# A change to a kernel

A Trainium2 kernel in raw Bass. Each change is traced through the code before it is run; then its result is given, and at the end why.

## The inputs

From the reference program:

~~~python
D_MODEL = 1024
BATCH = 1
SEQ = 256
DEPTH = 2
HEAD_DIM = 64
GROUP_HEADS = 4
GROUP_WIDTH = GROUP_HEADS * HEAD_DIM
N_GROUPS = 4
D_MIX = N_GROUPS * GROUP_WIDTH
NSA_HEADS = GROUP_HEADS
GDN_HEADS = GROUP_HEADS
MLSTM_HEADS = GROUP_HEADS
CMP_STRIDE = 16
CMP_BLOCK = 2 * CMP_STRIDE
CMP_HIDDEN = 256
SLC_BLOCK = 64
N_SLC = 16
N_LOCAL_SLC = 2
WINDOW = 512
Q_BLOCK = 128
FORCE = 1e6
N_BUCKETS = 32
MAX_DISTANCE = 128
SC_WIDTH = 3
GDN_CONV = 4
GDN_CHUNK = 64
MLSTM_CHUNK = 64
D_FF = 2816
N_SUBLAYERS = 3
EPS = 1e-6
D_IN = sum(s for _, s in IN_LAYOUT)
N_META = 16
N_EVEN = (DEPTH + 1) // 2
N_ODD = DEPTH // 2
LRU_WIDTH = D_MODEL // 2
LRU_HEADS = 4
LRU_HEAD_DIM = LRU_WIDTH // LRU_HEADS
CONV_WIDTH = 4
LRU_C = 8.0
MLA_HEADS = 8
MLA_NOPE = 64
MLA_ROPE = 32
MLA_V = 64
MLA_Q_RANK = D_MODEL // 4
MLA_KV_RANK = D_MODEL // 8
ATTN_BLOCK = 128
EVEN_IN = 2 * LRU_WIDTH + MLA_Q_RANK + MLA_KV_RANK + MLA_ROPE
EVEN_MIX = LRU_WIDTH + MLA_HEADS * MLA_V
RET_HEADS = 4
def setup_inputs(seed=0):
    out = dict(first_inputs(seed))
    for name, value in second_inputs(seed + 1).items():
        if name != "x":
            out[name + "_2"] = value
    return out
def setup_inputs(seed=0):
    import zlib
    import numpy as np
    out = dict(_drawn_inputs(seed))
    spreads = {}
    factors = {'norm_g': 3.759,
     'b_in': 3.134,
     'q_norm_g': 8.0,
     'k_norm_g': 8.0,
     'cmp_pos': 2.871,
     'gdn_A_log': 3.621,
     'gdn_norm_g': 8.0,
     'mlstm_norm_g': 8.0,
     'mix_norm_g': 7.314,
     'ev_conv_b_2': 3.943,
     'ev_b_rg_a_2': 47.018,
     'ev_b_rg_x_2': 26.474,
     'ev_q_norm_g_2': 8.0,
     'ev_kv_norm_g_2': 8.0}
    for name, (base, spread) in spreads.items():
        noise = np.random.default_rng([zlib.crc32(name.encode()), seed]).standard_normal(out[name].shape)
        drawn = base * np.exp(spread * noise) if base else spread * noise
        out[name] = jnp.asarray(drawn.astype(out[name].dtype))
    for name, factor in factors.items():
        out[name] = (out[name] * factor).astype(out[name].dtype)
    return out
~~~

## The kernel

This version passes the check below. Parts that the changes do not touch are left out, as marked.

~~~python
from collections import defaultdict
from contextlib import ExitStack
import numpy as np
import concourse.bass as bass
from concourse import mybir
F32 = mybir.dt.float32
ACT = mybir.ActivationFunctionType
ALU = mybir.AluOpType
AX = mybir.AxisListType
MUL, ADD, SUB, MAX, MIN = ALU.mult, ALU.add, ALU.subtract, ALU.max, ALU.min
P = 128
D = 1024
KD = D // P
T = 256
NMETA = 16
TA = T + NMETA
NL = 2
DH = 64
NH = 4
DFF = 2816
FT = DFF // P
CB = 8
R = 11
RM = 6
# ... lines 25 to 47 left out
ADA_CHUNKS = 24 * KD // CB
# ... lines 49 to 57 left out
    at, o = {}, 0
    for n, w in widths:
        at[n] = (o, o + w)
# ... lines 61 to 119 left out
def blocks_m(w, width=4):
    k, n = w.shape
    g = n // (width * P)
    return w.reshape(k // P, P, g, width, P).transpose(2, 0, 3, 1, 4).reshape(-1, P, P)
def to_chunks(blocks):
    n = blocks.shape[0] // CB
    return blocks.reshape(n, CB, P, P).transpose(0, 2, 1, 3).reshape(n, P, CB * P)
# ... lines 127 to 129 left out
def layout_layer(i, l):
# ... lines 131 to 134 left out
    parts = [
        blocks_t(pair_up(i["ffn1_w13"][l])), blocks_t(i["ffn1_w2"][l]),
        w_in[:4 * KD], blocks_m(tok), w_in[4 * KD:6 * KD],
        cmp_w.reshape(32, P, 2, P).transpose(0, 2, 1, 3).reshape(64, P, P),
        w_in[6 * KD:],
        blocks_t(i["w_out"][l]),
# ... lines 141 to 148 stand in the diff
        lo, hi = LAYER_PARAMS[name]
        out[:a.shape[0], lo:hi] = a.reshape(a.shape[0], -1)
    twice = lambda a: np.concatenate([a, a], 0)
# ... lines 152 to 176 left out
N2 = TA - NMETA
# ... lines 178 to 246 left out
def bc(ap, axis, n):
    u = ap.unsqueeze(axis)
    shape = list(u.shape)
    shape[axis] = n
    return u.broadcast_to(shape)
class Ring:
# ... lines 253 to 262 left out
    def after(self, mm, signal=None):
# ... lines 264 to 273 left out
    def flush(self):
        while self.spent:
            self.pe.drain().then_inc(self.free[self.spent.pop(0)], 1)
# ... lines 277 to 290 left out
def build_program(nc, io, at, names):
    wstream, params, consts_d, xT_d, table_d, out_d, scratch, wstream2, tables2_d, decay_d, meta_d, mod_stream = (
        io[n] for n in ("wstream", "params", "consts", "xT", "table", "out", "scratch", "wstream2", "tables2",
                        "decay", "metaT", "mod_stream"))
    with ExitStack() as ctx:
# ... lines 296 to 302 left out
        xT = sb("xT", [P, KD, TA])
        hT = sb("hT", [P, KD, TA])
        mod = sb("mod", [P, 3, 24])
        csil = sb("csil", [P, KD])
        small = sb("small", [P, 1200])
        arena = sb("arena", [P, ARENA])
        bank = [ctx.enter_context(nc.psum_tensor(f"bank{b}", [P, 512], F32)) for b in range(8)]
        def K(name, lo=0, hi=None):
            a, b = CONSTS[name]
            return cst[:, a + lo:(b if hi is None else a + hi)]
# ... lines 313 to 328 left out
        A = Carve(arena, 0, ARENA)
        hT_flat = hT[:, :, :].rearrange("p a b -> p (a b)")
        bias = A(NH, 400)
# ... lines 332 to 352 left out
        xsq = prB
# ... lines 354 to 379 left out
        S = A(4, 65)
# ... lines 381 to 414 left out
        yE = M2(KD, TA)
# ... lines 416 to 425 left out
        ret, gr = M2(16, N2), M2(16, N2)
        sqr = Carve(arena, M2.o, ARENA)
        M3 = Carve(hT_flat, 0, KD * TA)
        xsq2 = M3(KD, TA)
# ... lines 430 to 432 left out
        lnr = M4(TA)
# ... lines 434 to 439 left out
        ALL, REAL = slice(0, TA), slice(NMETA, TA)
# ... lines 441 to 446 left out
        acc_act = [sem(f"acc_full_for_scalar{b}") for b in range(2)]
# ... lines 448 to 450 left out
        tensor_done, vector_done, scalar_done = sem("tensor_done"), sem("vector_done"), sem("scalar_done")
        consts_in, x_in, params_in, table_in = sem("consts_in"), sem("x_in"), sem("params_in"), sem("table_in")
        spill, back, out_done = sem("bias_spilled"), sem("bias_back"), sem("out_done")
# ... lines 454 to 462 left out
        def _(sp):
            sp.dma_start(cst[:, :], consts_d).then_inc(consts_in, 16)
            sp.dma_start(table33[0:33, :], table_d).then_inc(table_in, 16)
            sp.dma_start(xT[:, :, NMETA:TA], xT_d).then_inc(x_in, 16)
            sp.dma_start(xT[:, :, 0:NMETA], meta_d).then_inc(meta_in, 16)
# ... lines 468 to 481 left out
                load(s, TURNS2 * R + s, wstream2)
# ... lines 483 to 493 stand in the diff
            W = Ring(pe, ring, landed, free)
# ... lines 495 to 501 left out
            def dense(out, rhs, kn, signal=None):
                for k in range(kn):
                    mm = pe.matmul(out, W.block(), rhs(k), start=k == 0, stop=k == kn - 1,
                                   skip_group_check=True)
                    W.after(mm, signal if k == kn - 1 else None)
                return mm
            def ada_sum(s, q):
                pe.wait_ge(vector_done, at[f"v_ada{s}_{q}"])
                for j in range(KD):
                    mm = pe.matmul(bank[7][:, q * KD + j:q * KD + j + 1], ada_acc[q % 2][:, j * P:(j + 1) * P],
                                   K("ones")[:, 0:1], start=True, stop=True)
# ... lines 513 to 529 stand in the diff
                pe.sem_clear(hid_done)
                for m in range(KD):
# ... lines 532 to 542 stand in the diff
                return slice(64 * (h % 2), 64 * (h % 2) + 64)
            def project(tiles):
# ... lines 545 to 552 stand in the diff
                for k in range(KD):
                    w = W.block(4)
                    for tt in range(2):
                        mm = pe.matmul(bank[tt][:, 0:NTC], hT[:, k, NMETA + tt * P:NMETA + (tt + 1) * P],
# ... lines 557 to 562 left out
            def compress():
# ... lines 564 to 569 left out
                t(pe.drain().then_inc(tensor_done, 1), "t_hidr")
# ... lines 571 to 671 left out
                t(pe.matmul(bank[b][:, 0:T], K("ones"), sq[:, src0 + 1, :], start=False, stop=True).then_inc(tensor_done, 1),
                  f"t_ssm{which}")
            def recurrent():
# ... lines 675 to 805 left out
                for c in range(4):
                    tt, hf = divmod(c, 2)
# ... lines 808 to 855 left out
            def out_proj():
                pe.wait_ge(vector_done, at["v_y"])
                for m in range(KD):
                    b = m % 2
                    claim(b)
                    dense(bank[b][:, 0:T], lambda k: yT[:, k, :], KD, acc_dve[b])
                W.flush()
            pe.wait_ge(consts_in, 16)
            pe.wait_ge(table_in, 16)
            for h in range(NH):
# ... lines 866 to 882 stand in the diff
                nsa()
                project((18, 19))
# ... lines 885 to 889 left out
                adaln(2)
                ffn(2)
                W.skip(LAYER_SLOTS - LAYER_CHUNKS)
# ... lines 893 to 911 stand in the diff
                def hidden(count):
# ... lines 913 to 919 stand in the diff
                hidden(F2 % R)
                pe.wait_ge(hid_done, F2 // R + 1)
                pe.sem_clear(hid_done)
                for m in range(KD):
# ... lines 924 to 929 stand in the diff
                    b = m % 2
                    claim(b)
                    dense(bank[b][:, 0:TA], x_of(ALL), KD, acc_act[b])
                W.flush()
                pe.wait_ge(scalar_done, at["s_sqp"])
                pe.matmul(bank[2][:, 0:TA], K("ones"), xsq2[:, 0, :], start=True, stop=False)
                pe.matmul(bank[2][:, 0:TA], K("ones"), xsq2[:, 1, :], start=False, stop=True)
                t(pe.matmul(bank[3][:, 0:TA], K("ones"), xsq2[:, 2, :], start=True, stop=True).then_inc(tensor_done, 1), "t_ssp")
                pe.wait_ge(vector_done, at["v_xc"])
                for n in range(8):
# ... lines 940 to 946 left out
                    t(pe.drain().then_inc(tensor_done, 1), f"t_rg{n}")
# ... lines 948 to 997 left out
            def value_product(h):
# ... lines 999 to 1003 left out
                vh = slice(h * DH, h * DH + DH)
                pe.matmul(o[:, 16:TA], v2[:, 1, vh], PTb[:, h % 2, 0:256], start=True, stop=False,
                          skip_group_check=True)
                pe.matmul(o[:, 144:TA], v2[:, 2, vh], PTb[:, h % 2, 256:384], start=False, stop=False,
# ... lines 1008 to 1018 stand in the diff
                    b = m % 2
# ... lines 1020 to 1026 stand in the diff
                    if g >= 2:
                        pe.wait_ge(scalar_done, at[f"s_vr{g - 2}"])
                    for k in range(KD):
                        w = W.block(4)
# ... lines 1031 to 1034 left out
                    t(pe.drain().then_inc(tensor_done, 1), f"t_vr{g}")
# ... lines 1036 to 1057 left out
                for h in range(NH):
                    pe.wait_ge(vector_done, at[f"v_sr{h}"])
                    for m in range(4):
                        b = 2 + m
                        if h:
                            pe.wait_ge(scalar_done, at[f"s_ret{h - 1}_{m}"])
# ... lines 1064 to 1071 left out
                        t(pe.matmul(o, vr[0:16, 0, vc_], sr[0:16, h, 0:N2], start=False, stop=True,
                                    skip_group_check=True).then_inc(tensor_done, 1), f"t_ret{h}_{m}")
# ... lines 1074 to 1077 left out
                    for m in range(4):
                        mm = pe.matmul(bank[b][:, 0:N2], K("ones"), sqh[:, m, :], start=m == 0, stop=m == 3)
                    t(mm.then_inc(tensor_done, 1), f"t_ssr{h}")
                pe.wait_ge(vector_done, at["v_yr"])
# ... lines 1082 to 1093 stand in the diff
        @block.scalar
        def _(act):
            s = Steps(names)
            half_ = lambda h: slice(64 * (h % 2), 64 * (h % 2) + 64)
            def take(b):
                act.wait_ge(acc_act[b], 1)
                act.sem_clear(acc_act[b])
            def inv_sqrt(dst, src, scale, eps, name_ln=None, name=None):
# ... lines 1102 to 1116 stand in the diff
                    act.wait_ge(vector_done, at[f"v_hm{i}_{k}"])
                    h = hT[:, k, NMETA:TA]
                    s(act.activation(h, h, ACT.Identity, bias=mod[:, i, k:k + 1]).then_inc(scalar_done, 1), f"s_h{i}_{k}")
            def load_modulation(l, i, c):
                act.wait_ge(mod_free[c % RM], 1)
                act.sem_clear(mod_free[c % RM])
                act.dma_start(mod_ring[:, c % RM, :], mod_stream[l * (3 * ADA_CHUNKS) + (i * ADA_CHUNKS + c)])\
                    .then_inc(mod_landed[c % RM], 16)
            def ffn():
                with act.Fori(0, 2):
                    for j in range(FT // 2):
                        b = j % 2
                        take(b)
                        act.activation(sil[:, b, :], bank[b][:, 0:T], ACT.Silu).then_inc(silu_done[b], 1)
# ... lines 1131 to 1195 left out
            def recurrent(l):
# ... lines 1197 to 1239 left out
                for n in range(2):
                    act.wait_ge(tensor_done, at[f"t_ot{n}"])
                    s(act.activation(OT[:, 2 * n:2 * n + 2, :], bank[5 + n][:, :], ACT.Copy).then_inc(scalar_done, 1))
                    s(act.activation(OTsq[:, 2 * n:2 * n + 2, :], bank[5 + n][:, :], ACT.Square).then_inc(scalar_done, 1),
                      "s_sq_o" if n else None)
                act.wait_ge(tensor_done, at["t_ss_o"])
                for n in range(2):
                    s(act.activation(rstd[:, 2 * n:2 * n + 2, :], bank[2 + n][:, :], ACT.Ln, bias=K("eps"),
                                     scale=1.0 / DH).then_inc(scalar_done, 1))
# ... lines 1249 to 1271 stand in the diff
                adaln(1, 0)
                project(l, range(4))
                nsa(l)
# ... lines 1275 to 1280 stand in the diff
            act.wait_ge(params_in, 16)
            act.wait_ge(meta_in, 16)
            s(act.drain().then_inc(scalar_done, 1), "s_b2_in")
# ... lines 1284 to 1293 stand in the diff
                    x = xT[:, k, tok_]
                    s(act.activation(x, x, ACT.Identity, bias=TB2(name, 8 * l + k, 8 * l + k + 1)).then_inc(scalar_done, 1), f"s_x{i}_{k}")
            def mlp(i):
                n = TA if i == 0 else N2
# ... lines 1298 to 1305 left out
            def even_mixer():
                dsts = [recp[:, m, 3:3 + TA] for m in range(4)] + [gate2[:, m, :] for m in range(4)] + \
                    [pq[:, 0, :], pq[:, 1, :], pkv[:, 0, :], kpe[:, 0, :], kpe[:, 1, :]]
                for m in range(NEV):
# ... lines 1310 to 1312 left out
                    if m in (3, 12):
                        s(act.drain().then_inc(scalar_done, 1), f"s_ev{m}")
                s(act.activation(xsq2[:, 0:2, :], pq, ACT.Square).then_inc(scalar_done, 1))
                s(act.activation(xsq2[:, 2, :], pkv[:, 0, :], ACT.Square).then_inc(scalar_done, 1), "s_sqp")
# ... lines 1317 to 1325 left out
                for n in range(8):
                    b = (4, 5, 6, 7, 2, 3, 4, 5)[n]
                    act.wait_ge(tensor_done, at[f"t_rg{n}"])
                    s(act.activation((rg, ig)[n // 4][:, n % 4, :], bank[b][:, 0:TA], ACT.Sigmoid,
                                     bias=TB2(("b_a", "b_x")[n // 4], n % 4, n % 4 + 1)).then_inc(scalar_done, 1), f"s_rg{n}")
# ... lines 1331 to 1369 left out
            def odd_mixer():
                for m in range(16):
# ... lines 1372 to 1377 left out
                    if m in (7, 15):
                        s(act.drain().then_inc(scalar_done, 1), f"s_od{m}")
# ... lines 1380 to 1385 left out
                for m in range(16):
                    b = m % 2
                    take(b)
                    act.activation(gr[:, m, :], bank[b][:, 0:N2], ACT.Silu).then_inc(acc_free[b], 1)
                s(act.drain().then_inc(scalar_done, 1), "s_gr")
                for h in range(NH):
                    for m in range(4):
                        act.wait_ge(tensor_done, at[f"t_ret{h}_{m}"])
                        if h and m == 0:
                            act.wait_ge(tensor_done, at[f"t_ssr{h - 1}"])
                        s(act.activation(sqh[:, m, :], bank[2 + m][:, 0:N2], ACT.Square).then_inc(scalar_done, 1))
                        s(act.activation(ret[:, 4 * h + m, :], bank[2 + m][:, 0:N2], ACT.Copy).then_inc(scalar_done, 1), f"s_ret{h}_{m}")
                    act.wait_ge(tensor_done, at[f"t_ssr{h}"])
                    inv_sqrt(rsr[:, h, :], bank[6 + h % 2][:, 0:N2], 1.0 / 512, K("eps2"), None, f"s_rsr{h}")
# ... lines 1400 to 1406 stand in the diff
            layer_norm(2)
# ... lines 1408 to 1410 left out
            act.dma_start(out_d, xT[:, :, NMETA:TA]).then_inc(out_done, 16)
            act.wait_ge(out_done, 16)
        @block.vector
        def _(dve):
            v = Steps(names)
            tt_, ts_, stt = dve.tensor_tensor, dve.tensor_scalar, dve.scalar_tensor_tensor
# ... lines 1417 to 1419 left out
            def open_mod_ring():
                for s in range(RM):
                    dve.sem_inc(mod_free[s], 1)
            def ada_chunk(i, c):
                q, k = divmod(c, KD)
                slot = c % RM
                dve.wait_ge(mod_landed[slot], 16)
                dve.sem_clear(mod_landed[slot])
                if c == 2 * KD:
                    dve.wait_ge(tensor_done, at[f"t_ada{i}_0"])
                if k == 0:
                    v(ts_(ada_acc[q % 2], mod_ring[:, slot, :], csil[:, 0:1], None, MUL).then_inc(vector_done, 1))
                else:
                    v(stt(ada_acc[q % 2], mod_ring[:, slot, :], csil[:, k:k + 1], ada_acc[q % 2], MUL, ADD)
                      .then_inc(vector_done, 1), f"v_ada{i}_{q}" if k == KD - 1 else None)
                dve.wait_ge(vector_done, v.n)
# ... lines 1436 to 1442 stand in the diff
                v(stt(m[:, 8:16], m[:, 8:16], 1.0, LP("norm_g", 8 * i, 8 * i + 8), ADD, MUL).then_inc(vector_done, 1))
# ... lines 1444 to 1446 left out
            def adaln(i):
                dve.wait_ge(scalar_done, at[f"s_rs{i}"])
                for k in range(KD):
                    v(stt(hT[:, k, NMETA:TA], xT[:, k, NMETA:TA], mod[:, i, 8 + k:9 + k], rstd[:, 0, :], MUL, MUL).then_inc(vector_done, 1),
                      f"v_hm{i}_{k}")
            def residual(i, tiles=range(KD)):
                for m in tiles:
                    b = m % 2
# ... lines 1455 to 1462 stand in the diff
                        b = j % 2
                        dve.wait_ge(silu_done[b], 1)
                        dve.sem_clear(silu_done[b])
# ... lines 1466 to 1479 stand in the diff
                    take(b)
                    tt_(tok[:, b, :], bank[b][:, 0:NTC], LP("bias_t"), ADD).then_inc(acc_free[b], 1)
                v(dve.drain().then_inc(vector_done, 1), "v_tok")
            def nsa():
                dve.wait_ge(scalar_done, at["s_pr3"])
                win = prA[:, TC, :].rearrange("p (n j) -> p j n", j=16)
                for g in range(2):
                    r, cols = slice(64 * g, 64 * g + 64), slice(NCMP * g, NCMP * (g + 1))
                    v(dve.memset(cmp_in[r, :, NCMP * (1 - g):NCMP * (2 - g)], 0.0).then_inc(vector_done, 1))
                    for hf in range(2):
                        v(tt_(cmp_in[r, 16 * hf:16 * hf + 16, cols], win[r, :, hf:hf + 15],
                              bc(LP("pos", 16 * hf, 16 * hf + 16)[r], 2, 15), ADD).then_inc(vector_done, 1),
# ... lines 1492 to 1494 left out
                v(stt(prA[:, 0:2, :], prA[:, 0:2, :], LP("q_g"), rstd[:, 0:2, :], MUL, MUL).then_inc(vector_done, 1))
                v(stt(prA[:, 2, :], prA[:, 2, :], LP("k_g"), rstd[:, 2, :], MUL, MUL).then_inc(vector_done, 1), "v_kn")
# ... lines 1497 to 1500 left out
                for c in range(ADA_CHUNKS // 2, ADA_CHUNKS):
                    ada_chunk(2, c)
                modulation(2)
# ... lines 1504 to 1509 stand in the diff
                          bank[2 + hp][:, :].rearrange("p (a b j) -> p a b j", a=2, b=2),
                          bc(bias[:, hp::2, P:2 * P], 1, 2), ADD).then_inc(vector_done, 1), f"v_lg{hp}")
                for u, b in ((2, 4), (3, 5), (4, 6), (5, 2)):
                    hp = u % 2
                    dve.wait_ge(tensor_done, at[f"t_lg{u}"])
                    v(tt_(L[:, u, :].rearrange("p (b j) -> p b j", b=2),
                          bank[b][:, :].rearrange("p (b j) -> p b j", b=2), bias[:, hp::2, 0:T], ADD).then_inc(vector_done, 1), f"v_lg{u}")
# ... lines 1517 to 1519 left out
                for n, (mx, r) in enumerate(((mx0, rows[0]), (mx1, rows[1]))):
                    v(dve.tensor_reduce(mx, r, AX.X, MAX).then_inc(vector_done, 1))
                    dve.wait_ge(vector_done, v.n)
                    v(tt_(r, r, bc(mx, 2, r.shape[2]), SUB).then_inc(vector_done, 1), f"v_sub{n}")
                for hp in range(2):
                    dve.wait_ge(tensor_done, at[f"t_lgc{hp}"])
                    for t_ in range(2):
                        a0 = 159 - P * t_
                        v(tt_(Lc[:, t_, hp::2, 0:15],
                              bank[3 + hp][:, t_ * 32:t_ * 32 + 32].rearrange("p (b n) -> p b n", b=2)[:, :, 0:15],
                              bias[:, hp::2, a0:a0 + 225:16], ADD).then_inc(vector_done, 1))
# ... lines 1531 to 1595 left out
            def recurrent():
# ... lines 1597 to 1626 left out
                for c in range(4):
                    t_, hf = divmod(c, 2)
# ... lines 1629 to 1712 left out
                for c in range(4):
                    t_, hf = divmod(c, 2)
# ... lines 1715 to 1749 left out
                for t_ in range(2):
                    v(tt_(O[:, t_, 4:8, :].rearrange("p (g a) d -> p a g d", a=2), Ot[:, t_, :, 2:4, 0:DH],
                          bc(den[:, t_], 3, DH), MUL).then_inc(vector_done, 1), "v_O" if t_ else None)
# ... lines 1753 to 1757 left out
                v(stt(yT[:, 4:6, :], OT[:, 0:2, :], LP("gdn_g"), rstd[:, 0:2, :], MUL, MUL).then_inc(vector_done, 1))
                v(stt(yT[:, 6:8, :], OT[:, 2:4, :], LP("mlstm_g"), rstd[:, 2:4, :], MUL, MUL).then_inc(vector_done, 1))
# ... lines 1760 to 1763 left out
            dve.memset(mcar[:, 0, :], 0.0)
            dve.memset(coef[:, 4:8], 1.0)
# ... lines 1766 to 1780 stand in the diff
                open_mod_ring()
                for c in range(ADA_CHUNKS // 2):
                    ada_chunk(2, c)
# ... lines 1784 to 1794 left out
            dve.wait_ge(scalar_done, at["s_b2_in"])
            def layer_norm(i):
# ... lines 1797 to 1804 stand in the diff
                    x = xT[:, k, tok_]
                    v(stt(x, x, TB2(name, 8 * l + k, 8 * l + k + 1), lnr[:, 0:n], MUL, MUL).then_inc(vector_done, 1), f"v_ln{i}_{k}")
            def residual2(i):
                tok_ = ALL if i < 2 else REAL
                n = tok_.stop - tok_.start
                for m in range(KD):
                    b = m % 2
# ... lines 1812 to 1818 stand in the diff
                    for j in range(count):
                        b = j % 2
# ... lines 1821 to 1823 left out
                    dve.drain().then_inc(hid_done, 1)
# ... lines 1825 to 1827 left out
            def rope(x, sw, tmp, cos, sin):
                n = x.shape[1]
                v(tt_(tmp, sw, bc(sin, 1, n), MUL).then_inc(vector_done, 1))
                v(tt_(x, x, bc(cos, 1, n), MUL).then_inc(vector_done, 1))
                dve.wait_ge(vector_done, v.n)
                v(tt_(x, x, tmp, ADD).then_inc(vector_done, 1))
            def even_mixer():
                lam = TB2("lam")
                v(stt(spa, lam, -1.0, lam, MUL, MAX).then_inc(vector_done, 1), "v_spa")
# ... lines 1837 to 1932 left out
            def odd_mixer():
# ... lines 1934 to 1945 left out
                for h in range(NH):
# ... lines 1947 to 1950 left out
                    v(tt_(r, r, bc(rsr[:, h, :], 1, 4), MUL).then_inc(vector_done, 1), "v_yr" if h == NH - 1 else None)
# ... lines 1952 to 1963 left out
def kernel(**inputs):
    import concourse.bacc as bacc
    from concourse.bass_utils import run_bass_kernel_spmd as run
# ... lines 1967 to 1973 stand in the diff
        "table": np.concatenate([i["t5_table"], np.full((1, NH), -BIG, np.float32)]),
        "wstream2": layout_block2(i),
        "tables2": layout_tables2(i),
        "decay": decay_table(),
        "metaT": np.ascontiguousarray(i["meta_tokens_2"].T.reshape(KD, P, NMETA).transpose(1, 0, 2)),
    }
    def program(at, names):
        nc = bacc.Bacc("TRN2", target_bir_lowering=False, num_devices=1)
        io = {n: nc.dram_tensor(f"in_{n}", a.shape, F32, kind="ExternalInput").ap() for n, a in arrays.items()}
        io["scratch"] = nc.dram_tensor("scratch", (NH, P, 512), F32).ap()
        io["out"] = nc.dram_tensor("out_y", (P, KD, T), F32, kind="ExternalOutput").ap()
# ... lines 1985 to 1991 left out
~~~

## The check

Each version is built for the chip and then run in the instruction-level simulator with its race detector on. The run must end, and the outputs must be finite and agree with the reference within bounds. A version can fail by a data race, a semaphore race, a deadlock, NaN or inf, wrong values, a read of memory that it has not written, or a refusal by the build. The simulator fills memory that was never written with NaN and refuses most reads of bytes that still belong to an earlier tile.

## Change 1, to the kernel above

~~~diff
--- before.py
+++ after.py
@@ -141,8 +141,9 @@
         blocks_t(pair_up(i["ffn2_w13"][l])), blocks_t(i["ffn2_w2"][l]),
         np.zeros(((LAYER_SLOTS - LAYER_CHUNKS) * CB, P, P), np.float32)]
     return to_chunks(np.concatenate(parts))
-def layout_modulation(i, l):
-    return to_chunks(blocks_m(i["ada_w"][l], CB))
+def layout_modulation(i):
+    chunks = [to_chunks(blocks_m(i["ada_w"][l], CB)) for l in range(NL)]
+    return np.concatenate(chunks + [chunks[0][:ADA_CHUNKS]])
 def layout_layer_params(i, l):
     out = np.zeros((P, NLP), np.float32)
     def put(name, a):
@@ -483,11 +484,17 @@
         @block.gpsimd
         def _(pool):
             for l in range(NL + 1):
+                if l == 1:
+                    pool.wait_ge(back, 16)
                 pool.wait_ge(layer_done, 3)
                 for s in (layer_done, tensor_done, vector_done, scalar_done, params_in):
                     pool.sem_clear(s)
                 for e in ("tensor", "vector", "scalar"):
                     pool.sem_inc(go[e], 1)
+                if l == 0:
+                    pool.wait_ge(spill, 16)
+                    pool.dma_start(bias, bass.AP(scratch.tensor, 128, [[511, P], [P * 512, NH], [1, 400]]))\
+                        .then_inc(back, 16)
         @block.tensor
         def _(pe):
             t = Steps(names)
@@ -513,17 +520,20 @@
                 t(mm.then_inc(tensor_done, 1), f"t_ada{s}_{q}")
             def adaln(s):
                 for k in range(KD):
-                    pe.wait_ge(scalar_done, at[f"s_sq{s}_{k // 4}"])
+                    pe.wait_ge(scalar_done, at[f"s_sq{s}_{k // 2}"])
                     mm = pe.matmul(bank[6][:, 0:T], K("ones"), xsq[:, k, :], start=k == 0, stop=k == KD - 1)
                 t(mm.then_inc(tensor_done, 1), f"t_ss{s}")
+            def first_h(s):
+                def tile(k):
+                    pe.wait_ge(scalar_done, at[f"s_h{s}_{k}"])
+                    return hT[:, k, NMETA:TA]
+                return tile
             def ffn(s):
-                for k in range(KD):
-                    pe.wait_ge(scalar_done, at[f"s_h{s}_{k}"])
                 with pe.Fori(0, 2) as turn:
                     for j in range(FT // 2):
                         b = j % 2
                         claim(b)
-                        dense(bank[b][:, 0:T], lambda k: hT[:, k, NMETA:TA], KD)
+                        dense(bank[b][:, 0:T], first_h(s) if j == 0 else lambda k: hT[:, k, NMETA:TA], KD)
                         dense(bank[b][:, T:2 * T], lambda k: hT[:, k, NMETA:TA], KD, acc_act[b])
                     W.flush()
                 pe.wait_ge(hid_done, 2)
@@ -532,11 +542,10 @@
                     b = m % 2
                     claim(b)
                     dense(bank[b][:, 0:T], lambda k: hid[:, k, :], FT, acc_dve[b])
-                    if s == 0 and m in (3, 6):
-                        ada_sum(1, m // 4)
+                    if m in (3, 6):
+                        ada_sum(s + 1, m // 4)
                 W.flush()
-                if s == 0:
-                    ada_sum(1, 2)
+                ada_sum(s + 1, 2)
             def norm_sum(name, b, lhs, src, n, w8=None):
                 t(pe.matmul(bank[b][:, 0:n], lhs, src, start=True, stop=True).then_inc(tensor_done, 1), name)
             def half(h):
@@ -545,8 +554,7 @@
                 for m in tiles:
                     b = m % 2
                     claim(b)
-                    dense(bank[b][:, 0:T], lambda k: hT[:, k, NMETA:TA], KD, acc_act[b])
-                W.flush()
+                    dense(bank[b][:, 0:T], first_h(1) if m == 0 else lambda k: hT[:, k, NMETA:TA], KD, acc_act[b])
             def project_tokens():
                 claim(0)
                 claim(1)
@@ -866,17 +874,15 @@
                 mm = pe.matmul(bank[2 + h][:, :], table33[0:33, h:h + 1].broadcast_to([33, P]), K("buckets")[0:33, :],
                                start=True, stop=True)
             t(mm.then_inc(tensor_done, 1), "t_table")
+            for q in range(3):
+                ada_sum("first", q)
             next_layer(pe, "tensor")
             with pe.Fori(0, NL):
                 t.n = 0
                 pe.wait_ge(params_in, 16)
                 adaln(0)
-                for q in range(3):
-                    ada_sum(0, q)
                 ffn(0)
                 adaln(1)
-                for k in range(KD):
-                    pe.wait_ge(scalar_done, at[f"s_h1_{k}"])
                 project(range(4))
                 ada_sum(2, 0)
                 project_tokens()
@@ -893,19 +899,27 @@
                 next_layer(pe, "tensor")
             t.n = 0
             x_of = lambda tok_: (lambda k: xT[:, k, tok_])
+            def feature_sum(i, pair):
+                tok_ = ALL if i < 2 else REAL
+                pe.wait_ge(vector_done, at[f"v_b{i}_{pair}"])
+                for k in (2 * pair, 2 * pair + 1):
+                    mm = pe.matmul(bank[7][:, 0:tok_.stop - tok_.start], K("ones"), xT[:, k, tok_], start=k == 0,
+                                   stop=k == KD - 1)
+                return mm
+            def first_x(i, tok_):
+                def tile(k):
+                    pe.wait_ge(scalar_done, at[f"s_x{i}_{k}"])
+                    return xT[:, k, tok_]
+                return tile
             def layer_norm(i):
                 tok_ = ALL if i < 2 else REAL
                 n = tok_.stop - tok_.start
-                pe.wait_ge(vector_done, at[f"v_b{i}_1"])
+                mm = feature_sum(i, KD // 2 - 1)
+                t(mm.then_inc(tensor_done, 1), f"t_mean{i}")
                 for k in range(KD):
-                    mm = pe.matmul(bank[7][:, 0:n], K("ones"), xT[:, k, tok_], start=k == 0, stop=k == KD - 1)
-                t(mm.then_inc(tensor_done, 1), f"t_mean{i}")
-                pe.wait_ge(scalar_done, at[f"s_xsq{i}"])
-                for k in range(KD):
-                    mm = pe.matmul(bank[7][:, 0:n], K("ones"), xsq2[:, k, 0:n], start=k == 0, stop=k == KD - 1)
+                    pe.wait_ge(scalar_done, at[f"s_xsq{i}_{k // 2}"])
+                    mm = pe.matmul(bank[6][:, 0:n], K("ones"), xsq2[:, k, 0:n], start=k == 0, stop=k == KD - 1)
                 t(mm.then_inc(tensor_done, 1), f"t_var{i}")
-                for k in range(KD):
-                    pe.wait_ge(scalar_done, at[f"s_x{i}_{k}"])
             def mlp(i):
                 tok_ = ALL if i == 0 else REAL
                 n = tok_.stop - tok_.start
@@ -913,7 +927,7 @@
                     for j in range(count):
                         b = j % 2
                         claim(b)
-                        dense(bank[b][:, 0:n], x_of(tok_), KD, acc_act[b])
+                        dense(bank[b][:, 0:n], first_x(2 * i, tok_) if j == 0 else x_of(tok_), KD, acc_act[b])
                     W.flush()
                 with pe.Fori(0, F2 // R):
                     hidden(R)
@@ -924,6 +938,8 @@
                     b = m % 2
                     claim(b)
                     dense(bank[b][:, 0:n], lambda k: hid2[:, k, 0:n], F2, acc_dve[b])
+                    if m in (3, 5, 7):
+                        feature_sum(2 * i + 1, (m - 3) // 2)
                 W.flush()
             def even_mixer():
                 for m in range(NEV):
@@ -1008,11 +1024,13 @@
                           skip_group_check=True)
                 t(pe.matmul(o, v2[0:16, 0, vh], PTa[0:16, h % 2, :], start=False, stop=True,
                             skip_group_check=True).then_inc(tensor_done, 1), f"t_o{h}")
-            def mix_out(rhs, kn, n):
+            def mix_out(i, rhs, kn, n):
                 for m in range(KD):
                     b = m % 2
                     claim(b)
                     dense(bank[b][:, 0:n], rhs, kn, acc_dve[b])
+                    if m in (3, 5, 7):
+                        feature_sum(i, (m - 3) // 2)
                 W.flush()
             def odd_mixer():
                 for m in range(16):
@@ -1020,7 +1038,7 @@
                     claim(b)
                     tok_ = REAL if m < 8 else ALL
                     n = tok_.stop - tok_.start
-                    dense(bank[b][:, 0:n], x_of(tok_), KD, acc_act[b])
+                    dense(bank[b][:, 0:n], first_x(1, tok_) if m == 0 else x_of(tok_), KD, acc_act[b])
                 W.flush()
                 for g in range(4):
                     bs = (2, 3, 4) if g % 2 == 0 else (5, 6, 7)
@@ -1082,12 +1100,12 @@
             pe.wait_ge(scalar_done, at["s_b2_in"])
             even_mixer()
             pe.wait_ge(vector_done, at["v_yE"])
-            mix_out(lambda k: yE[:, k, :], KD, TA)
+            mix_out(0, lambda k: yE[:, k, :], KD, TA)
             layer_norm(0)
             mlp(0)
             layer_norm(1)
             odd_mixer()
-            mix_out(lambda k: ret[:, k, :], 16, N2)
+            mix_out(2, lambda k: ret[:, k, :], 16, N2)
             layer_norm(2)
             mlp(1)
             layer_norm(3)
@@ -1102,15 +1120,12 @@
                 s(act.activation(dst, src, ACT.Ln, bias=eps, scale=scale).then_inc(scalar_done, 1), name_ln)
                 act.wait_ge(scalar_done, s.n)
                 s(act.activation(dst, dst, ACT.Exp, scale=-0.5).then_inc(scalar_done, 1), name)
-            def adaln(i, prev, l=None):
-                for hf in range(2):
+            def adaln(i, prev):
+                for pair in range(KD // 2):
                     if prev is not None:
-                        act.wait_ge(vector_done, at[f"v_x{prev}_{hf}"])
-                    ks = slice(4 * hf, 4 * hf + 4)
-                    s(act.activation(xsq[:, ks, :], xT[:, ks, NMETA:TA], ACT.Square).then_inc(scalar_done, 1), f"s_sq{i}_{hf}")
-                if i == 0:
-                    for c in range(ADA_CHUNKS):
-                        load_modulation(l, 0, c)
+                        act.wait_ge(vector_done, at[f"v_x{prev}_{pair}"])
+                    ks = slice(2 * pair, 2 * pair + 2)
+                    s(act.activation(xsq[:, ks, :], xT[:, ks, NMETA:TA], ACT.Square).then_inc(scalar_done, 1), f"s_sq{i}_{pair}")
                 act.wait_ge(tensor_done, at[f"t_ss{i}"])
                 inv_sqrt(rstd[:, 0, :], bank[6][:, 0:T], 1.0 / D, K("eps"), f"s_ln{i}", f"s_rs{i}")
                 for k in range(KD):
@@ -1249,23 +1264,24 @@
                 act.wait_ge(scalar_done, s.n)
                 s(act.activation(rstd, rstd, ACT.Exp, scale=-0.5).then_inc(scalar_done, 1), "s_rs_o")
             act.wait_ge(consts_in, 16)
-            act.activation(csil[:, :], K("c"), ACT.Silu)
+            s(act.activation(csil[:, :], K("c"), ACT.Silu).then_inc(scalar_done, 1), "s_csil")
+            for c in range(RM):
+                load_modulation(0, 0, c)
             act.wait_ge(tensor_done, at["t_table"])
             for h in range(NH):
                 act.activation(table_rows[:, h, :], bank[2 + h][:, :], ACT.Copy)
             act.drain()
             act.dma_start(scratch.rearrange("h p n -> p h n"), table_rows).then_inc(spill, 16)
-            act.wait_ge(spill, 16)
-            act.dma_start(bias, bass.AP(scratch.tensor, 128, [[511, P], [P * 512, NH], [1, 400]]))\
-                .then_inc(back, 16)
-            act.wait_ge(back, 16)
+            for c in range(RM, ADA_CHUNKS):
+                load_modulation(0, 0, c)
             act.wait_ge(x_in, 16)
             next_layer(act, "scalar")
             with act.Fori(0, NL) as l:
                 s.n = 0
                 act.dma_start(lp[:, :], params[l]).then_inc(params_in, 16)
                 act.wait_ge(params_in, 16)
-                adaln(0, None, l)
+                adaln(0, None)
+                act.wait_ge(spill, 16)
                 ffn()
                 for c in range(ADA_CHUNKS):
                     load_modulation(l, 1, c)
@@ -1275,6 +1291,8 @@
                 recurrent(l)
                 adaln(2, 1)
                 ffn()
+                for c in range(ADA_CHUNKS):
+                    load_modulation(l, 3, c)
                 next_layer(act, "scalar")
             s.n = 0
             act.dma_start(tb2, tables2_d).then_inc(params_in, 16)
@@ -1284,10 +1302,13 @@
             def layer_norm(i):
                 tok_ = ALL if i < 2 else REAL
                 n = tok_.stop - tok_.start
-                act.wait_ge(vector_done, at[f"v_cen{i}"])
-                s(act.activation(xsq2[:, :, 0:n], xT[:, :, tok_], ACT.Square).then_inc(scalar_done, 1), f"s_xsq{i}")
+                for pair in range(KD // 2):
+                    act.wait_ge(vector_done, at[f"v_cen{i}_{pair}"])
+                    ks = slice(2 * pair, 2 * pair + 2)
+                    s(act.activation(xsq2[:, ks, 0:n], xT[:, ks, tok_], ACT.Square).then_inc(scalar_done, 1),
+                      f"s_xsq{i}_{pair}")
                 act.wait_ge(tensor_done, at[f"t_var{i}"])
-                inv_sqrt(lnr[:, 0:n], bank[7][:, 0:n], 1.0 / D, K("eps2"), None, f"s_lnr{i}")
+                inv_sqrt(lnr[:, 0:n], bank[6][:, 0:n], 1.0 / D, K("eps2"), None, f"s_lnr{i}")
                 l, name = i // 2, "ln_mix_b" if i % 2 == 0 else "ln_mlp_b"
                 for k in range(KD):
                     act.wait_ge(vector_done, at[f"v_ln{i}_{k}"])
@@ -1400,7 +1421,7 @@
             even_mixer()
             layer_norm(0)
             mlp(0)
-            act.wait_ge(vector_done, at["v_b1_1"])
+            act.wait_ge(vector_done, at["v_b1_3"])
             act.dma_start(decay, decay_d.rearrange("p (h n) -> p h n", h=NH)).then_inc(decay_in, 16)
             layer_norm(1)
             odd_mixer()
@@ -1436,7 +1457,8 @@
                 if c + RM < ADA_CHUNKS:
                     dve.sem_inc(mod_free[slot], 1)
             def modulation(i):
-                dve.wait_ge(tensor_done, at[f"t_ada{i}_2"])
+                if i:
+                    dve.wait_ge(tensor_done, at[f"t_ada{i}_2"])
                 m = mod[:, i, :]
                 v(tt_(m, bank[7][:, 0:24], LP("ada_b", 24 * i, 24 * i + 24), ADD).then_inc(vector_done, 1), f"v_mod{i}")
                 dve.wait_ge(vector_done, v.n)
@@ -1455,8 +1477,8 @@
                     take(b)
                     x = xT[:, m, NMETA:TA]
                     stt(x, bank[b][:, 0:T], mod[:, i, 16 + m:17 + m], x, MUL, ADD).then_inc(acc_free[b], 1)
-                    if m % 4 == 3:
-                        v(dve.drain().then_inc(vector_done, 1), f"v_x{i}_{m // 4}")
+                    if m % 2 == 1:
+                        v(dve.drain().then_inc(vector_done, 1), f"v_x{i}_{m // 2}")
             def ffn(i):
                 with dve.Fori(0, 2) as turn:
                     for j in range(FT // 2):
@@ -1466,14 +1488,10 @@
                         tt_(hid[:, turn * (FT // 2) + j, :], sil[:, b, :], bank[b][:, T:2 * T], MUL)\
                             .then_inc(acc_free[b], 1)
                     dve.drain().then_inc(hid_done, 1)
-                if i == 0:
-                    open_mod_ring()
-                if i == 2:
-                    residual(i)
-                    return
+                open_mod_ring()
                 for m in range(KD):
                     for c in range(3 * m, 3 * m + 3):
-                        ada_chunk(1, c)
+                        ada_chunk(i + 1, c)
                     residual(i, [m])
             def tokens():
                 for b in range(2):
@@ -1504,6 +1522,7 @@
                 short_conv()
                 dve.wait_ge(scalar_done, at["s_kcrs"])
                 v(stt(kc[:, 0:15], bank[5][:, 0:15], LP("k_g"), crs[:, 0:15], MUL, MUL).then_inc(vector_done, 1), "v_kc")
+                dve.wait_ge(back, 16)
                 for hp in range(2):
                     dve.wait_ge(tensor_done, at[f"t_lg{hp}"])
                     v(tt_(L[:, hp, :].rearrange("p (a b j) -> p a b j", a=2, b=2),
@@ -1766,15 +1785,17 @@
             dve.memset(vn[:, :, :, DH:DH + 1], 1.0)
             dve.wait_ge(consts_in, 16)
             dve.wait_ge(x_in, 16)
+            dve.wait_ge(scalar_done, at["s_csil"])
+            open_mod_ring()
+            for c in range(ADA_CHUNKS):
+                ada_chunk("first", c)
             next_layer(dve, "vector")
             with dve.Fori(0, NL):
                 v.n = 0
                 dve.wait_ge(params_in, 16)
-                open_mod_ring()
-                for c in range(ADA_CHUNKS):
-                    ada_chunk(0, c)
                 modulation(0)
                 adaln(0)
+                dve.wait_ge(spill, 16)
                 ffn(0)
                 modulation(1)
                 adaln(1)
@@ -1797,8 +1818,9 @@
                 tok_ = ALL if i < 2 else REAL
                 n = tok_.stop - tok_.start
                 dve.wait_ge(tensor_done, at[f"t_mean{i}"])
-                x = xT[:, :, tok_]
-                v(stt(x, bc(bank[7][:, 0:n], 1, KD), -1.0 / D, x, MUL, ADD).then_inc(vector_done, 1), f"v_cen{i}")
+                for pair in range(KD // 2):
+                    x = xT[:, 2 * pair:2 * pair + 2, tok_]
+                    v(stt(x, bc(bank[7][:, 0:n], 1, 2), -1.0 / D, x, MUL, ADD).then_inc(vector_done, 1), f"v_cen{i}_{pair}")
                 dve.wait_ge(scalar_done, at[f"s_lnr{i}"])
                 l, name = i // 2, "ln_mix_g" if i % 2 == 0 else "ln_mlp_g"
                 for k in range(KD):
@@ -1812,7 +1834,8 @@
                     take(b)
                     x = xT[:, m, tok_]
                     stt(x, x, RES_ALPHA, bank[b][:, 0:n], MUL, ADD).then_inc(acc_free[b], 1)
-                v(dve.drain().then_inc(vector_done, 1), f"v_b{i}_1")
+                    if m % 2 == 1:
+                        v(dve.drain().then_inc(vector_done, 1), f"v_b{i}_{m // 2}")
             def mlp(i):
                 n = TA if i == 0 else N2
                 def hidden(base, count):
@@ -1967,7 +1990,7 @@
     i = {k: np.asarray(v) for k, v in inputs.items()}
     arrays = {
         "wstream": np.concatenate([layout_layer(i, l) for l in range(NL)]),
-        "mod_stream": np.concatenate([layout_modulation(i, l) for l in range(NL)]),
+        "mod_stream": layout_modulation(i),
         "params": np.stack([layout_layer_params(i, l) for l in range(NL)]),
         "consts": layout_consts(i["c"][0]),
         "xT": np.ascontiguousarray(i["x"][0].T.reshape(KD, P, T).transpose(1, 0, 2)),
~~~

### Trace

1. The diff, in order.
- `layout_modulation` appends layer 0's first 24 chunks.
- Pool issues the `bias` DMA after the first barrier and waits for `back` at `l == 1`.
- PE: per-pair `s_sq`; `first_h` moves the `s_h` waits into the first dense; `ada_sum(s + 1, ...)` runs in both ffn calls; `project` loses `W.flush()`; `ada_sum("first", q)` joins the prologue.
- PE block 2: `feature_sum` accumulates bank 7 early, variance moves to bank 6, `first_x` replaces the bulk `s_x` waits.
- ACT: pairwise squares, `s_csil`, prologue modulation loads, a `spill` wait before `ffn`, loads `(l, 3, c)`, pairwise `xsq2`, `v_b1_3`.
- DVE: `modulation(0)` without a tensor wait, `v_x` and `v_b` per pair, chunk sets "first" and 3, waits on `spill` and `back`, centring per pair.

2. Is the new modulation index in range? `ADA_CHUNKS` = 24·8/8 = 24, so one layer has 72 chunks and the array has 168. `load_modulation(l, 3, c)` gives 72l + 72 + c. For l=0 this is 72..95, layer 1's first set. For l=1 it is 144..167, the appended copy. The last index is 167, so it fits.

3. Does the `mod_ring` handshake balance? A set opens 6 slots and adds 18 increments while `c + RM < 24`, giving 24 permits for 24 loads. Slot c % 6 ends aligned. In the prologue, ACT waits on `mod_free`, DVE opens after `s_csil`, and `s_csil` comes from ACT before the loads. ACT issues 6 loads, then waits for `t_table`, which PE raises before its `ada_sum`. DVE consumes chunks 0..5 and waits for chunk 6, which ACT loads after the table copies. No cycle forms. At c=16 DVE waits `t_adafirst_0`; PE has that after chunk 7's `v_adafirst_0`. ACT's prologue loads need only DVE, so this closes.

4. Does ffn(2) with set 3 stall? DVE per m runs chunks 3m..3m+2, then the residual. PE at m=3 needs `v_ada3_0` (c=7, reached at DVE m=2). At m=6 it needs q=1 (c=15, DVE m=5). DVE at c=16 (m=5) needs `t_ada3_0`, issued by PE after its m=3 dense, whose claim needs only residual m=1. ACT's loads follow its whole ffn loop, and DVE opens the ring after its hidden loop, so ACT has no unfinished work ahead. Closed.

5. Is `ada_acc` overwritten while PE reads it? Set 3 writes half 0 after `modulation(2)`, which waits `t_ada2_2`. Half 0's use for q=2 waits `t_ada3_0`. From "first" to set 1, and from set 3 to the next layer's set 1, `next_layer` lies between. Its body is left out, but pool's `wait_ge(layer_done, 3)` precedes every `go`.

6. `modulation(0)` reads bank 7 with no `t_ada` wait. Its writers are the prologue or the previous ffn(2), both before PE's `next_layer`. PE's `adaln(0)` uses bank 6, and ffn(0)'s first write to bank 7 waits for `v_ada1_0`, later on DVE than that read. No overlap remains.

7. `vector_done` and `scalar_done` now count in the prologue too. Pool clears them only after all three engines report, and each engine sets its Steps count to zero at the loop top. `spill` and `back` are never cleared, so the per-layer waits of 16 stay met by one DMA.

8. Who orders `bias`? Pool waits `spill`, which covers the scratch write, then loads. DVE's first printed read in `nsa` follows `dve.wait_ge(back, 16)`. Later reads are on DVE behind it. The DMA is a plain copy, which the Trainium skill's DMA page allows from GpSimd; a source may repeat bytes.

9. Could `table_rows` still be draining to scratch when its bytes are reused? ACT and DVE both wait `spill` before the ffn. The squares into `xsq`, `hT`, and the prologue writes of `mod_ring` and `ada_acc` come earlier. The allocations of `table_rows`, `mod_ring` and `ada_acc` are left out, so an overlap there cannot be shown; the placement of the waits points to an overlap with ffn buffers.

10. Removed waits in `ffn` and `project`: `first_h` waits for each `s_h{s}_{k}` before using tile k, in the first dense, covering all eight. The second half-bank dense and later m follow on PE. `project((18,19))` never has m == 0 and needs none. In `project`, eight blocks per m fill a chunk that carries a signal. The Ring body is left out; the printed `flush` frees everything in `spent`, and `out_proj` flushes later. At most a few slots of 11 are held longer, so no printed line shows starvation.

11. Pairwise `v_x` and `s_sq`: residual drains at m=1,3,5,7 name pairs 0..3; ACT squares the same pairs; PE waits k//2. `xsq` was already written while PE read `hid` (after m=3), so starting after m=1 meets the same buffers.

12. `feature_sum`: at m=3,5,7 it handles pairs 0,1,2, requiring residuals 1,3,5. PE's own claims need at most m−2, and DVE can finish m=5 before PE needs it at m=7. `layer_norm` adds pair 3 with `stop`. The start at k=0 clears only bank 7; the interleaved dense groups are in banks 0 and 1. The skill's PSUM page bounds a zero region by bank, so the partial sum survives.

13. Was bank 7 still being read at that point? For i=2, the final `inv_sqrt` from bank 7 (h=3) precedes `v_yr`, which PE waits on. For i=1 and 3, DVE's centring precedes `s_x`, already waited. For i=0 `v_yE` and then `v_b0_0` precede it; the mixer detail is left out.

14. Centring writes `xT` after `t_mean`, the increment on PE's last mean matmul; matmuls complete in program order per the TensorE page. ACT squares wait on each `v_cen` pair, PE on each `s_xsq` pair, and `v_ln` follows `s_lnr`, so the same-engine read is ordered across ACT. Bank 6's next writers come after `first_x`, behind the ACT read. `v_b1_1` became `v_b1_3` before the `decay` DMA. Other users of the old names would be in unseen lines.

15. Weighing: no printed fault was found. The riskiest new access is the prologue filling of `mod_ring` and `ada_acc` beside `table_rows`, whose layout is unseen; for the deferred `bias`, `dve.wait_ge(back, 16)` closes the read, and for bank 7 the `v_b{i}_{pair}` waits do. The forecast is a pass, with a data race as the main alternative.

Verdict before the run: it passes the check (chance of passing: 76 in 100).

### Result

The version passed the check.

## Why change 1 passed

A near version failed with a data race:

~~~text
PsumBankConflict: PSUM bank conflict (core 0): PE WRITE(bank7) and the earlier DVE READ(bank7) both use PSUM bank 7, partitions 0-31, and nothing orders them: the earlier instruction is DVE instruction #894 and engine PE is only synchronized with DVE instructions through #891.
[cut]
~~~

From that version to this one (the hunks that bear on the fault; 17 others are left out):

~~~diff
--- before.py
+++ after.py
@@ -913,5 +919,5 @@
                 for k in range(KD):
                     pe.wait_ge(scalar_done, at[f"s_xsq{i}_{k // 2}"])
-                    mm = pe.matmul(bank[7][:, 0:n], K("ones"), xsq2[:, k, 0:n], start=k == 0, stop=k == KD - 1)
+                    mm = pe.matmul(bank[6][:, 0:n], K("ones"), xsq2[:, k, 0:n], start=k == 0, stop=k == KD - 1)
                 t(mm.then_inc(tensor_done, 1), f"t_var{i}")
             def mlp(i):
@@ -1303,5 +1309,5 @@
                       f"s_xsq{i}_{pair}")
                 act.wait_ge(tensor_done, at[f"t_var{i}"])
-                inv_sqrt(lnr[:, 0:n], bank[7][:, 0:n], 1.0 / D, K("eps2"), None, f"s_lnr{i}")
+                inv_sqrt(lnr[:, 0:n], bank[6][:, 0:n], 1.0 / D, K("eps2"), None, f"s_lnr{i}")
                 l, name = i // 2, "ln_mix_b" if i % 2 == 0 else "ln_mlp_b"
                 for k in range(KD):
~~~

The tightest place is the block-2 layer norm. DVE now centres in four instructions, each reading `bc(bank[7][:, 0:n], 1, 2)`. PE's first variance matmul waits only for `s_xsq{i}_{k // 2}`, at k=0 `s_xsq{i}_0`, which ACT raises after `v_cen{i}_0`. So PE can write while DVE still reads bank 7 for pairs 1 to 3. What keeps this right is that the sum goes to `bank[6][:, 0:n]`, with `inv_sqrt` reading bank 6.

The near version already had the pairwise waits but wrote that sum to `bank[7][:, 0:n]`. Its message has PE writing bank 7 against DVE read #894, with PE synchronized only through #891. Likely #891 is pair 0's centring and #894 pair 3's, three instructions on; the message does not name the lines. Before the change one `stt` read bank 7 for all eight tiles and one `s_xsq{i}` followed it, so bank 7 could be reused.

The deciding rule comes from the message, and the Trainium skill's PSUM page agrees: two engines touching one bank in the same quadrant must be ordered. Bank 6 adds no conflict in the printed lines: before i=2 its last reader, ACT's h=2 `inv_sqrt`, precedes `v_yr`, on which PE waits.

The trace in hindsight. The deciding place is step 14, but only partly argued: it follows `xT`, the squares and bank 6's later writers, and never asks why the variance left bank 7, where centring of pairs 1 to 3 may still be reading. Step 15 therefore names other riskiest accesses. Steps 12 and 13 do close the early feature sums against earlier bank-7 readers, for i=1, 2 and 3. Recounted: 168 chunks with last index 167, 6 + 18 = 24 permits, and pairs 0, 1, 2 at m = 3, 5, 7 all agree.

Steps 9, 10 and 13 (for i=0) rested on left-out lines: the prologue's buffer layout, the Ring body and the even mixer. The pass settles those doubts for the checker only; a chip was not run.

To carry over. When one read of a PSUM bank is split into several and the consumer chain is released after the first, check that the next writer of that bank waits for the last read, or uses another bank.
